# A change to a kernel

A Trainium2 kernel in raw Bass. Each change is traced through the code before it is run; then its result is given, and at the end why.

## The inputs

From the reference program:

~~~python
D_MODEL = 2048
BATCH = 1
SEQ = 256
DEPTH = 1
F32 = jnp.float32
MIX_WIDTH = D_MODEL
N_MIXERS = 4
GROUP_WIDTH = MIX_WIDTH // N_MIXERS
SWA_HEADS = 8
SWA_KV_HEADS = 2
SWA_HEAD_DIM = GROUP_WIDTH // SWA_HEADS
WINDOW = 128
SWA_BLOCK = 128
CONV_CH = GROUP_WIDTH
CONV_WIDTH = 31
MLA_HEADS = 4
MLA_Q_LORA = 512
MLA_KV_LORA = 256
MLA_NOPE = 128
MLA_ROPE = 64
MLA_V = GROUP_WIDTH // MLA_HEADS
MLA_QBLK = 128
ROPE_THETA = 10000.0
SSM_CH = GROUP_WIDTH
SSM_GROUP_IN = 16
SSM_GROUPS = SSM_CH // SSM_GROUP_IN
SSM_STATE = 64
DT_MIN = 0.001
DT_MAX = 0.1
REL_BUCKETS = 32
REL_MAX_DIST = 128
MEM_TOKENS = 256
XA_HEADS = 4
XA_HEAD_DIM = 128
N_EXPERT_GROUPS = 4
EXPERTS_PER_GROUP = 8
N_EXPERTS = N_EXPERT_GROUPS * EXPERTS_PER_GROUP
EXPERT_TOPK = 2
EXPERT_FF = 512
EXPERT_BLOCK = 256
NORM_EPS = 1e-6
NEG_INF = -1e30
IN_WIDTH = sum(IN_SPLITS)
kernel_name = 'hybrid_parallel_heads_hmoe_trunk'
~~~

The reference program's inputs, by name, type and shape:

~~~text
x: float32 [1, 256, 2048]
mem: float32 [1, 256, 2048]
rel_bias: float32 [32, 8]
ln_mix_g: float32 [1, 2048]
w_in: float32 [1, 2048, 3136]
swa_qn_g: float32 [1, 64]
swa_kn_g: float32 [1, 64]
swa_sinks: float32 [1, 8]
conv_dw_w: float32 [1, 31, 512]
conv_dw_b: float32 [1, 512]
conv_ln_g: float32 [1, 512]
conv_ln_b: float32 [1, 512]
conv_pw_w: float32 [1, 512, 512]
conv_pw_b: float32 [1, 512]
mla_qa_g: float32 [1, 512]
mla_kva_g: float32 [1, 256]
mla_wq_b: float32 [1, 512, 768]
mla_wkv_b: float32 [1, 256, 1024]
mla_qn_nope_g: float32 [1, 128]
mla_qn_rope_g: float32 [1, 64]
mla_kn_nope_g: float32 [1, 128]
mla_kn_rope_g: float32 [1, 64]
ssm_a_re: float32 [1, 32, 64]
ssm_a_im: float32 [1, 32, 64]
ssm_log_dt: float32 [1, 32]
ssm_b_re: float32 [1, 32, 64, 16]
ssm_b_im: float32 [1, 32, 64, 16]
ssm_c_re: float32 [1, 32, 16, 64]
ssm_c_im: float32 [1, 32, 16, 64]
ssm_d: float32 [1, 512]
ssm_glu_w: float32 [1, 512, 512]
ssm_glu_b: float32 [1, 512]
mix_out_g: float32 [1, 2048]
w_out: float32 [1, 2048, 2048]
ln_cross_g: float32 [1, 2048]
mem_ln_g: float32 [1, 2048]
xa_wq: float32 [1, 2048, 512]
xa_wk: float32 [1, 2048, 512]
xa_wv: float32 [1, 2048, 512]
xa_qn_g: float32 [1, 128]
xa_kn_g: float32 [1, 128]
xa_wo: float32 [1, 512, 2048]
ln_moe_g: float32 [1, 2048]
moe_w_group: float32 [1, 2048, 4]
moe_b_group: float32 [1, 4]
moe_w_expert: float32 [1, 2048, 32]
moe_b_expert: float32 [1, 32]
moe_w_gate: float32 [1, 32, 2048, 512]
moe_w_up: float32 [1, 32, 2048, 512]
moe_w_down: float32 [1, 32, 512, 2048]
~~~

## The kernel

This version passes the check below. Parts that the changes do not touch are left out, as marked.

~~~python
from contextlib import ExitStack
import numpy as np
import concourse.bass as bass
from concourse import mybir
F32 = mybir.dt.float32
F32R = mybir.dt.float32r
I32 = mybir.dt.int32
U32 = mybir.dt.uint32
ALU = mybir.AluOpType
ACT = mybir.ActivationFunctionType
AX = mybir.AxisListType
P = 128
T = 256
TT = T // P
D = 2048
# ... lines 16 to 29 left out
N_GROUPS, PER_GROUP = 4, 8
N_EXP = N_GROUPS * PER_GROUP
FF = 512
SLOTS = 32
COLS = 4
TABLE = 2 * T // SLOTS + 2
FIRST = 8
MAIN = FIRST + 1
PIECE = 2048
# ... lines 39 to 41 left out
WIDE = 2 * PIECE
PPE = 6
MOE_RING = 10
SLOT_ORDER = (3, 7, 9, 4, 8, 0, 1, 2, 5, 6)
# ... lines 46 to 48 left out
for _n, _w in (("ident", 128), ("eps", 1), ("ones", 128), ("ltri", 128), ("slot", 128), ("rev", 32), ("rev_group", 32),
# ... lines 50 to 57 left out
def constants():
# ... lines 59 to 62 left out
    put("ident", np.eye(P))
# ... lines 64 to 68 left out
    put("slot", np.arange(128)[None, :] % SLOTS + 1)
    put("rev", 64 - np.arange(N_EXP)[None, :])
    put("rev_group", 64 - (np.arange(N_EXP) // PER_GROUP)[None, :])
# ... lines 72 to 90 left out
def task_order():
# ... lines 92 to 103 left out
    t += [f"wo{n}{part}" for n in range(4) for part in ("abcd" if n in SEVEN else "01")]
# ... lines 105 to 111 left out
TASK_NO = {name: i for i, name in enumerate(TASKS)}
# ... lines 113 to 128 left out
PIECE_NO = {key: i for i, key in enumerate(PIECES)}
NP = len(PIECES)
MAIN_ORDER = [SLOT_ORDER[(PPE * FIRST + k) % MOE_RING] for k in range(MOE_RING)]
LOOP_SLOTS = MAIN_ORDER[:PPE]
HEAD_PIECES = PPE * MAIN
HEAD_USES = [len([g for g in range(HEAD_PIECES) if SLOT_ORDER[g % MOE_RING] == i]) for i in range(MOE_RING)]
MAIN_PIECES = PPE * (N_EXP - MAIN)
FLOW = ("sel", "chosen_w", "x_rows", "x_rows_out", "x_cols", "x_cols_out", "pieces_done", "gu_out", "turned", "gate_th",
        "hid_part", "hid", "at_filled", "at_out", "y_out", "mixed", "added")
# ... lines 138 to 149 left out
SEMS = [
    "psum_filled", "psum_drained", "act_order", "dve_order", "pool_order",
    "row0_turned", "ident_in", "const_in", "front_const_in", "bias_in", "x_in0", "x_in1", "params_in", "state_in", "ssm_in", "gain_in", "rows_in", "mem_in", "mem1_in",
    "mem_gain_in", "cross_gain_in", "router_in", "dist_out", "band_in",
    "zeroed", "mean_sq", "root", "xn", "step_size", "lam_in", "lam_out", "ssm_lam", "ssm_b", "ssm_c", "scan_done",
    "conv_part", "conv_sum", "cq_n", "ckv_n", "mq_n", "mkv_n", "sq_n", "mem_sq", "mem_n", "gelu_in", "gelu_th", "gelu",
    "ml_max", "ml_exp", "ml_p", "sl_max", "sl_exp", "sl_p", "glu_o", "kx_n", "og_sq", "og_n", "conv_sq",
    "conv_y", "conv_th", "conv_z", "c_sq", "c_n", "qx_n", "xl_max", "xl_exp", "xl_p", "m_sq", "m_scale", "router_w", "g_parts",
    "g_exp", "choice", "columns", "tables", "sink_in", "sel", "chosen_w", "x_rows", "x_rows_out", "x_cols", "x_cols_out",
    "pieces_done", "gu_out", "turned", "gate_th", "hid_part", "hid", "at_filled", "at_out", "y_out", "mixed", "added",
    "za_half", "wo_half", "wo_t", "wo_s", "wo_free", "wo_add", "row0_mixed", "over_part", "quarter_done", "last_down", "last_out", "last_mixed", "last_added", "last_copied", "stored",
]
def trunk(nc, inp, const_d, bucket_d, out):
    ctx = ExitStack()
    with ctx:
        def sb(name, shape, dt=F32, stack=ctx):
            return stack.enter_context(nc.sbuf_tensor(name, shape, dt))
        s = {n: ctx.enter_context(nc.semaphore(n)) for n in SEMS}
        head = {n: s[n] for n in FLOW}
        main = {n: ctx.enter_context(nc.semaphore(f"main_{n}")) for n in FLOW}
        main_in = [ctx.enter_context(nc.semaphore(f"main_in{i}")) for i in range(MOE_RING)]
        wide_in = [ctx.enter_context(nc.semaphore(f"wide_in{i}")) for i in range(MOE_RING)]
        slot_in = [ctx.enter_context(nc.semaphore(f"slot_in{i}")) for i in range(FRONT_RING)]
        bank = [ctx.enter_context(nc.psum_tensor(f"bank{i}", [P, 512], F32)) for i in range(8)]
# ... lines 174 to 178 left out
        ident = const("ident")
        X = sb("x_tok", [P, TT, D])
        ring = sb("ring", [P, RING * PIECE])
# ... lines 182 to 184 left out
        posm = sb("pos_masked", [P, TT, N_EXP])
        wgt = sb("token_weight", [P, TT, N_EXP])
# ... lines 187 to 213 left out
        scr = ring[:, FRONT_RING * PIECE:RING * PIECE]
# ... lines 215 to 268 left out
        late = sb("late_ring", [P, LATE * PIECE])
        YS = sb("y_slots", [P, 512])
        XGS = sb("x_slots", [P, 512])
        Y = sb("tokens_out", [P, TT, D])
        SEL = sb("select", [P, TT, SLOTS])
        GUS = sb("gate_up", [P, 256])
        XGT = sb("x_gathered", [P, 2, 4, COLS, SLOTS])
# ... lines 276 to 279 left out
        SWT = sb("weight_slots", [P, TT, P])
        TS = sb("token_columns", [P, 2 * TT])
        PD, RS = TS[:, 0:TT], TS[:, TT:2 * TT]
        RT = Y[:, 0, 0:1024]
        WR = Y[:, 0, 1024:1024 + KD * 36].rearrange("p (k n) -> p k n", k=KD)
        RB = Y[:, 1, :]
# ... lines 286 to 289 left out
        rows_bank, cols_bank, gu_bank, turn_bank = others[0:4]
        mix = others[4:7] + [bank[tab_at]]
        turned = turn_bank[:, 0:256].rearrange("p (t c) -> p t c", t=2)
# ... lines 293 to 312 left out
        in_w = inp["w_in"][0].rearrange("(p k) n -> p k n", k=KD)
        def piece_source(key):
# ... lines 315 to 318 left out
            if g in ("xv", "xk", "xq"):
                w = inp[{"xv": "xa_wv", "xk": "xa_wk", "xq": "xa_wq"}[g]][0]
                return w.rearrange("(p k) n -> p k n", k=KD)[:, 4 * q:4 * q + 4, :], 4, 512
            if g in ("glu", "pw"):
                w = inp[{"glu": "ssm_glu_w", "pw": "conv_pw_w"}[g]][0]
                return w.rearrange("(k p) n -> p k n", p=P), 4, 512
            if g == "wqb":
                w = inp["mla_wq_b"][0].rearrange("(p k) n -> p k n", k=4)
                return w[:, :, 384 * q:384 * q + 384], 4, 384
            if g == "wkvb":
                return inp["mla_wkv_b"][0].rearrange("(p k) n -> p k n", k=2), 2, 1024
            if g == "co":
                w = inp["xa_wo"][0].rearrange("(k p) n -> p k n", p=P)
                return w[:, :, 512 * q:512 * q + 512], 4, 512
            n = int(g[2:])
            w = inp["w_out"][0].rearrange("(k p) n -> p k n", p=P)
            return w[:, 4 * q:4 * q + 4, 512 * n:512 * n + 512], 4, 512
        def piece_view(key):
            _, k, n = piece_source(key)
            a = (PIECE_NO[key] % FRONT_RING) * PIECE
            return ring[:, a:a + k * n].rearrange("p (k n) -> p k n", k=k)
        def moe_source(e, q):
            if q < 4:
                w = inp["moe_w_up" if q % 2 else "moe_w_gate"][0].rearrange("e (p k) n -> p e k n", k=KD)
                return w[:, e, 8 * (q // 2):8 * (q // 2) + 8, :]
            w = inp["moe_w_down"][0].rearrange("e (h p k) n -> p e h k n", p=P, k=2)
            return w[:, e, q - 4, :, :]
        def moe_slot(i):
            if i < RING // 2:
                return ring[:, i * WIDE:i * WIDE + WIDE]
            a = (i - RING // 2) * WIDE
            return late[:, a:a + WIDE]
        def shape4(ap, q):
# ... lines 352 to 360 stand in the diff
            def sp_load(dst, src, sem):
                sp.dma_start(dst, src).then_inc(s[sem], 16)
            def expert(g):
                j, q, i = g // PPE, g % PPE, SLOT_ORDER[g % MOE_RING]
                sp.dma_start(shape4(moe_slot(i), q), moe_source(j, q)).then_inc(wide_in[i], 16)
            def first(*places):
                for place in places:
                    expert_half(SLOT_ORDER.index(place // 2), place % 2)
            def expert_half(g, h):
                j, q, i = g // PPE, g % PPE, SLOT_ORDER[g % MOE_RING]
                n = 4 if q < 4 else 1
                sp.dma_start(moe_slot(i)[:, PIECE * h:PIECE * h + PIECE].rearrange("p (k n) -> p k n", k=n),
                             moe_source(j, q)[:, n * h:n * h + n, :]).then_inc(wide_in[i], 16)
            sp.dma_start(X[:, 0, :], inp["x"][0, 0:P, :]).then_inc(s["x_in0"], 16)
            sp.dma_start(X[:, 1, :], inp["x"][0, P:T, :]).then_inc(s["x_in1"], 16)
            for i, key in enumerate(PIECES):
                if i >= FRONT_RING:
                    g, q = PIECES[i - FRONT_RING]
                    if g == "za" and q < 2:
                        sp.wait_ge(s["za_half"], 1)
                    elif g == "wo0" and q in WO_ORDER[0:2]:
                        sp.wait_ge(s["wo_half"], 1)
                    elif g in [f"wo{n}" for n in SEVEN]:
                        if q in (PAIRS[0][0], PAIRS[1][0]):
                            sp.wait_ge(s["wo_free"], SEVEN.index(int(g[2])) + 1)
# ... lines 386 to 391 left out
                if key == ("u", 3):
                    sp.dma_start(KF[:, :], const_d[:, N_KEPT:N_CONST]).then_inc(s["front_const_in"], 16)
                    for c, name in enumerate(("ssm_b_re", "ssm_b_im")):
                        sp_load(b_raw[:, c, :].rearrange("p (j i) -> p j i", i=16),
                             inp[name][0].rearrange("(j g) n i -> (g n) j i", g=2), "ssm_in")
                    for c, name in enumerate(("ssm_c_re", "ssm_c_im")):
                        sp_load(c_raw[:, c, 0:256].rearrange("p (j n) -> p j n", j=4),
                             inp[name][0].rearrange("(j g) o n -> (g o) j n", g=8), "ssm_in")
# ... lines 400 to 402 left out
                    sp.dma_start(XN[:, :], inp["mem"][0, 0:P, :]).then_inc(s["mem_in"], 16)
                    sp.dma_start(GB[:, :], inp["mem_ln_g"].to_broadcast([P, D])).then_inc(s["mem_gain_in"], 16)
                if key == ("cq", 0):
                    wait_filled(sp, "ssmC1")
                    sp.dma_start(XNO, inp["mem"][0, P:T, :]).then_inc(s["mem1_in"], 16)
# ... lines 408 to 413 left out
                if key == ("wo1", PAIRS[0][1]):
                    wait_filled(sp, "mo1")
                    sp.dma_start(GB2, inp["ln_cross_g"].to_broadcast([P, D])).then_inc(s["cross_gain_in"], 16)
                if key == ("co", 1):
                    wait_filled(sp, "wo3d")
                    for a, b, name in ((0, 4, "moe_w_group"), (4, 36, "moe_w_expert")):
                        sp.dma_start(WR[:, :, a:b], inp[name][0].rearrange("(k p) n -> p k n", p=P)).then_inc(
# ... lines 421 to 437 left out
            for h in range(2):
                if h == 0:
                    sp.wait_ge(s["quarter_done"], 1)
                else:
                    sp.wait_ge(head["pieces_done"], 2)
                for g in range(SPLIT):
                    expert_half(MOE_RING + g, h)
            for g in range(MOE_RING + SPLIT, HEAD_PIECES):
                sp.wait_ge(head["pieces_done"], g - MOE_RING + 1)
# ... lines 447 to 457 stand in the diff
                sp.wait_ge(head["pieces_done"], HEAD_PIECES - MOE_RING + g - PPE + 1)
                main_expert(g)
            sp.wait_ge(s["tables"], 1)
            n_reg = sp.value_load(n_blk[0:1, 0:1], min_val=2, max_val=TABLE)
            with sp.Fori(1, n_reg) as i:
                e = sp.value_load(blk_e[0:1, bass.ds(i, 1)], min_val=0, max_val=N_EXP - 1)
                for q in range(PPE):
                    sp.wait_ge(head["pieces_done"], tally(i, PPE, q + 1))
                    slot = LOOP_SLOTS[q]
                    sp.dma_start(moe_slot(slot).rearrange("p (e k n) -> p e k n", e=1, k=8 if q < 4 else 2),
                                 moe_source(bass.ds(e, 1), q)).then_inc(wide_in[slot], 16)
            for g in range(MOE_RING, MAIN_PIECES):
# ... lines 470 to 477 stand in the diff
            sp.wait_ge(s["stored"], 16 * TT * COLS)
        @block.gpsimd
        def _(pool):
            def load(dst, src, sem):
                pool.dma_start(dst, src).then_inc(s[sem], 16)
            load(VR[0:TAPS, 0:P], inp["conv_dw_w"][0].rearrange("w (k p) -> (w k) p", p=P), "params_in")
            for name, n in ROW_SIZE[:12]:
                load(VR[ROW[name]:ROW[name] + n, P:2 * P], inp[name][0].rearrange("(k p) -> k p", p=P), "params_in")
            for name in ("swa_qn_g", "swa_kn_g"):
                for i in range(2):
                    load(VR[ROW[name]:ROW[name] + 1, P + 64 * i:P + 64 * i + 64], inp[name], "params_in")
            load(VR[0:N_BUCKET, 256:264], inp["rel_bias"], "bias_in")
            load(VR[0:N_BUCKET + 1, 264:264 + BIAS_W], bucket_d, "bias_in")
            o = 0
            for name, n in (("swa_sinks", 8), ("mla_qn_rope_g", 64), ("mla_kn_rope_g", 64), ("moe_b_group", 4),
                            ("moe_b_expert", 32)):
                load(BC[:, o:o + n], inp[name].to_broadcast([P, n]), "rows_in")
                o += n
            load(GL[:, 0:4], inp["mla_qa_g"][0].rearrange("(p k) -> p k", k=4), "rows_in")
            load(GL[:, 4:6], inp["mla_kva_g"][0].rearrange("(p k) -> p k", k=2), "rows_in")
            load(GK[:, :], inp["ln_moe_g"][0].rearrange("(p k) -> p k", k=KD), "rows_in")
        @block.tensor
        def _(pe):
# ... lines 501 to 512 left out
            def transposes(name, ins, parts=P, cols=P):
                b = fill(name, cols=len(ins) * cols, parts=parts)
                for i, a in enumerate(ins):
                    mm = pe.transpose(b[:, cols * i:cols * i + cols], a, ident[0:a.shape[0], 0:a.shape[0]])
# ... lines 517 to 521 left out
            def token_major(name, pieces, lhs, tt, n, cols, at=0):
                b = fill(name, cols=cols)
                chunks = [(key, c) for key in pieces for c in range(piece_source(key)[1])]
                for i, (key, c) in enumerate(chunks):
# ... lines 526 to 531 left out
            def feature_major(name, pieces, rhs, first, n, between=None):
                if between is None:
# ... lines 534 to 538 left out
                for f in range(2):
                    if f and between is not None:
# ... lines 541 to 543 left out
                    for i, (key, c) in enumerate(chunks):
# ... lines 545 to 548 left out
                        if name == "za1" and f == 1 and i == 7:
                            mm.then_inc(s["za_half"], 1)
# ... lines 551 to 561 left out
            def c_products(half):
                b = fill(f"y{half}")
                for f in range(2):
                    pe.wait_ge(s["scan_done"], 4 * half + 2 * f + 2)
                    for q in range(4):
                        for c in range(2):
                            mm = pe.matmul(b[32 * q:32 * q + 32, T * f:T * f + T],
                                           CL[:, c, 2 * half + f, 32 * q:32 * q + 32], XS[:, c, 4 * f + q],
# ... lines 570 to 591 left out
            pe.transpose(b[:, 0:TAPS], VR[0:TAPS, 0:P], ident[0:TAPS, 0:TAPS])
            filled(pe.transpose(b[:, TAPS:TAPS + NROW], VR[0:NROW, P:2 * P], ident[0:NROW, 0:NROW]))
# ... lines 594 to 661 left out
            def window_scores(name, n, places):
# ... lines 663 to 666 left out
                for i, at in enumerate(places):
                    h = HEAD_AT[at]
                    r = slice(64 * (h % 2), 64 * (h % 2) + 64)
# ... lines 670 to 729 left out
            def latent_scores(name, n, heads):
                w = P * (n + 1)
                b = fill(name, cols=len(heads) * w)
                for i, h in enumerate(heads):
                    q = slice(P * n, P * n + P)
# ... lines 735 to 772 left out
            def mix_out(n, tt, places, b):
                for i in places:
# ... lines 775 to 780 left out
                    if tt == 1 and i == 1:
                        mm.then_inc(s["wo_half"], 1)
# ... lines 783 to 787 left out
            def mix_out_seven(n):
# ... lines 789 to 792 left out
                def weights(side, half):
                    def chunk(j):
# ... lines 795 to 797 left out
                        return piece_view(key)[:, j % 4, T * half:T * half + T]
                    return chunk
                def sums(w, need):
                    def chunk(j):
                        if j % 4 == 0:
                            pe.wait_ge(s["wo_s"], 8 * at + 4 * (j // 4) + need)
                        return w[:, j, :]
                    return chunk
                def thirds(j):
                    if j % 4 == 0:
                        pe.wait_ge(s["wo_s"], 8 * at + 4 * (j // 4) + 3)
# ... lines 809 to 811 left out
                a, b, c, d = (fill(f"wo{n}{part}") for part in "abcd")
                product(a[:, 0:T], rows(0, 0), weights(0, 0))
                product(b[:, 0:T], rows(1, 0), weights(1, 0))
                pe.wait_ge(s["wo_t"], 8)
                filled(product(a[:, T:2 * T], turned_sum(1), sums(s2, 2)))
                if n < 3:
                    product(d[:, T:2 * T], turned_sum(2), thirds).then_inc(s["wo_free"], 1)
                pe.wait_ge(s["wo_s"], 8 * at + 8)
                filled(product(b[:, T:2 * T], turned_sum(3), weights(1, 1)))
                filled(product(c[:, 0:T], turned_sum(0), sums(s1, 1)))
                if n == 3:
                    product(d[:, T:2 * T], turned_sum(2), thirds).then_inc(s["wo_free"], 1)
# ... lines 824 to 839 left out
            def cross_query(half):
                b = bank[TASK_NO["xq1"] % 8]
                for q in (2 * half, 2 * half + 1):
# ... lines 843 to 933 left out
            def gather(f, b, tts=range(TT)):
                for tt in tts:
                    pe.wait_ge(f["sel"], tally(b, 2, tt + 1))
                    for c in range(COLS):
                        mm = pe.matmul(rows_bank[SLOTS * c:SLOTS * c + SLOTS, :], SEL[:, tt, :],
# ... lines 939 to 942 left out
            def keep_busy(n):
                for _ in range(n):
                    pe.matmul(gu_bank[:, 0:256], ident, X[:, 0, 0:256], start=True, stop=True)
# ... lines 946 to 954 left out
            def turn_rows(f, b):
                pe.wait_ge(f["x_rows_out"], tally(b, 1, 1))
                for k in range(4):
                    mm = pe.transpose(cols_bank[:, P * k:P * k + P], XGS[:, P * k:P * k + P], ident)
                mm.then_inc(f["x_cols"], 1)
            def gate_up(f, b, i, at, arrived_at, slots):
                if i == 0:
                    pe.wait_ge(f["x_cols_out"], tally(b, 1, 1))
                    pe.wait_ge(f["gu_out"], tally(b, 1, 0))
                if i % 2 == 0:
                    for slot in slots:
                        pe.wait_ge(*arrived_at(slot))
                pieces = [moe_slot(slot) for slot in slots]
                for k in range(4 * i, 4 * i + 4):
                    for c in range(COLS):
                        a = FF * (k % 8) + 256 * (c % 2)
                        mm = pe.matmul(gu_bank[SLOTS * c:SLOTS * c + SLOTS, 0:256], XGT[:, at, k % 4, k // 4, :],
                                       pieces[c // 2][:, a:a + 256], start=k == 0, stop=k == KD - 1)
                if f is head and isinstance(b, int) and b + i == 0:
                    mm.then_inc(s["quarter_done"], 1)
                if i % 2:
                    mm.then_inc(f["pieces_done"], 2)
            def turn_weights(f, b):
                pe.wait_ge(f["chosen_w"], tally(b, 2, 2))
                pe.wait_ge(f["hid"], tally(b, 1, 0))
                for tt in range(TT):
                    mm = pe.transpose(turn_bank[:, 256 + P * tt:256 + P * tt + P], SW[:, tt, :], ident)
                mm.then_inc(f["at_filled"], 1)
            def turn_hidden(f, b):
                pe.wait_ge(f["at_out"], tally(b, 1, 1))
                pe.wait_ge(f["gu_out"], tally(b, 1, 1))
                for t in range(2):
                    mm = pe.transpose(turn_bank[:, P * t:P * t + P], GUS[:, :].rearrange("p (f t) -> p t f", t=2)[:, t, :], ident)
                mm.then_inc(f["turned"], 1)
            def hidden_chunk(k):
                return HID[:, k % 2, SLOTS * (k // 2):SLOTS * (k // 2) + SLOTS]
            def down(f, b, arrived_at, slots):
                pe.wait_ge(f["hid"], tally(b, 1, 1))
                for k in range(4):
                    if k % 2 == 0:
                        pe.wait_ge(*arrived_at(slots[k // 2]))
                    w = moe_slot(slots[k // 2])[:, PIECE * (k % 2):PIECE * (k % 2) + PIECE]
                    for c in range(COLS):
                        mm = pe.matmul(rows_bank[SLOTS * c:SLOTS * c + SLOTS, :], hidden_chunk(k),
                                       w[:, 512 * c:512 * c + 512], start=k == 0, stop=k == 3)
                    if k % 2:
                        mm.then_inc(f["pieces_done"], 1)
            def combine(f, b, tt):
                if tt == 0:
                    pe.wait_ge(f["y_out"], tally(b, 1, 1))
                    pe.wait_ge(f["at_out"], tally(b, 1, 1))
                pe.wait_ge(f["added"], tally(b, 2, tt))
                for c in range(COLS):
# ... lines 1008 to 1039 stand in the diff
            turn_rows(head, 0)
            keep_busy(1)
            def arrived_first(g):
                slot = SLOT_ORDER[g % MOE_RING]
                return wide_in[slot], 16 * (g // MOE_RING + 2) + (16 if g >= MOE_RING and g % MOE_RING < SPLIT else 0)
            def straight(f, j, last, place, arrived_at):
                if f is head and j == 0:
                    for i in range(3):
# ... lines 1048 to 1051 left out
                        gate_up(f, j, i, 0, arrived_at, place[2 * (i // 2):2 * (i // 2) + 2])
                    gather(f, 1)
                    turn_weights(f, j)
                    gate_up(f, j, 3, 0, arrived_at, place[2:4])
                    turn_rows(f, 1)
                    turn_hidden(f, j)
                    return
                gate_up(f, j, 0, j % 2, arrived_at, place[0:2])
                if f is head and j == 1:
                    wait_task(pe, "tab")
# ... lines 1062 to 1067 stand in the diff
                if j < last:
                    turn_rows(f, j + 1)
                if j:
                    combine(f, j - 1, 1)
                turn_weights(f, j)
                gate_up(f, j, 3, j % 2, arrived_at, place[2:4])
                turn_hidden(f, j)
            for j in range(FIRST):
                place = [SLOT_ORDER[(PPE * j + q) % MOE_RING] for q in range(PPE)]
                def arrived_head(slot, j=j, place=place):
                    return arrived_first(PPE * j + place.index(slot))
                straight(head, j, FIRST - 1, place, arrived_head)
                down(head, j, arrived_head, place[4:6])
            for tt in range(TT):
                combine(head, FIRST - 1, tt)
            n_reg = pe.value_load(n_blk[0:1, 0:1], min_val=2, max_val=TABLE)
            with pe.Fori(1, n_reg) as i:
                def arrived_late(slot):
                    return wide_in[slot], i * 16 + 16 * HEAD_USES[slot] + (16 if slot in SLOT_ORDER[:SPLIT] else 0)
                gather(head, i)
                turn_rows(head, i)
                for n in range(4):
                    if n == 3:
                        turn_weights(head, i)
                    gate_up(head, i, n, 1, arrived_late, LOOP_SLOTS[2 * (n // 2):2 * (n // 2) + 2])
                turn_hidden(head, i)
                down(head, i, arrived_late, LOOP_SLOTS[4:6])
                for tt in range(TT):
                    combine(head, i, tt)
            pe.wait_ge(head["added"], tally(n_reg, 2, 0))
            gather(main, 0)
            turn_rows(main, 0)
# ... lines 1100 to 1119 stand in the diff
            task = [0]
            act.dma_start(K[:, 0:N_FIRST], const_d[:, 0:N_FIRST]).then_inc(s["ident_in"], 16)
            act.dma_start(GM[:, :], inp["ln_mix_g"][0].rearrange("(p k) -> p k", k=KD)).then_inc(s["gain_in"], 16)
            for r, name in enumerate(("ssm_a_re", "ssm_a_im")):
                act.dma_start(SR[:, r, :], inp[name][0].rearrange("(j g) n -> j (g n)", g=2)).then_inc(s["state_in"], 16)
            act.dma_start(SM[0:SSM_TILES, 0:2], inp["ssm_log_dt"][0].rearrange("(j g) -> j g", g=2)).then_inc(
                s["state_in"], 16)
            def drain(name, dst, view=None, cols=512, parts=P, func=ACT.Copy, scale=1.0, bias=None):
# ... lines 1128 to 1130 left out
                src = src if view is None else view(src)
                task[0] += 1
                if bias is None:
# ... lines 1134 to 1137 left out
            def drain_parts(name, parts):
# ... lines 1139 to 1142 left out
                for i, (dst, src, kw) in enumerate(parts):
# ... lines 1144 to 1177 left out
            for q in range(4):
                act.wait_ge(s["psum_filled"], q + 1)
                for k in range(4):
                    nc.scalar.activation(HT[:, 4 * q + k, 0:P], bank[q][:, P * k:P * k + P], ACT.Copy,
# ... lines 1182 to 1243 left out
            for tt in range(TT):
                drain_parts(f"cqT{tt}", [(CQT[:, k, P * tt:P * tt + P], lambda b, k=k: b[:, P * k:P * k + P],
                                          dict(func=ACT.Copy, scale=GL[:, k:k + 1])) for k in range(4)])
            drain_parts("ckvT", [(CKVT[:, k, :], lambda b, k=k: b[:, T * k:T * k + T],
                                  dict(func=ACT.Copy, scale=GL[:, 4 + k:5 + k])) for k in range(2)])
# ... lines 1249 to 1317 left out
            act.wait_ge(s["row0_mixed"], 1)
# ... lines 1319 to 1343 left out
            def quarter_square(n, c):
                wait_task(act, f"co{c}{n}")
                st.link(nc.scalar.activation(XGS[:, :], X[:, n, 512 * c:512 * c + 512], ACT.Square,
# ... lines 1347 to 1352 left out
            def group_exps(tt):
                act.wait_ge(s["g_parts"], tt + 1)
                part = RB[:, 8 * tt:8 * tt + 8]
                nc.scalar.activation(part[:, 0:4], part[:, 0:4], ACT.Exp, accum_out=part[:, 6:7]).then_inc(s["g_exp"], 1)
                nc.scalar.activation(part[:, 4:5], part[:, 4:5], ACT.Exp).then_inc(s["g_exp"], 1)
# ... lines 1358 to 1395 left out
            def drain_rows(f, b):
                act.wait_ge(f["x_rows"], tally(b, 1, 1))
                act.wait_ge(f["x_cols"], tally(b, 1, 0))
                nc.scalar.activation(XGS[:, :], rows_bank[:, :], ACT.Copy).then_inc(f["x_rows_out"], 1)
            def block_middle(f, b):
                act.wait_ge(f["at_filled"], tally(b, 1, 1))
                act.wait_ge(f["mixed"], tally(b, 2, 0))
                nc.scalar.activation(flat(SWT[:, :, :]), turn_bank[:, 256:512], ACT.Copy).then_inc(f["at_out"], 1)
                act.wait_ge(f["pieces_done"], tally(b, PPE, 4))
                nc.scalar.activation(GUS[:, :], gu_bank[:, 0:256], ACT.Copy).then_inc(f["gu_out"], 1)
                act.wait_ge(f["turned"], tally(b, 1, 1))
                nc.scalar.activation(TH[:, :, :], gate_t, ACT.Tanh, scale=0.5).then_inc(f["gate_th"], 1)
            def block_end(f, b):
                act.wait_ge(f["pieces_done"], tally(b, PPE, PPE))
                nc.scalar.activation(YS[:, :], rows_bank[:, :], ACT.Copy).then_inc(f["y_out"], 1)
# ... lines 1411 to 1423 left out
                block_end(head, i)
            act.wait_ge(head["mixed"], tally(n_reg, 2, 0))
            drain_rows(main, 0)
            last = N_EXP - MAIN - 1
            for j in range(last + 1):
                if j < last:
                    drain_rows(main, j + 1)
# ... lines 1431 to 1443 stand in the diff
            link = st.link
            v = nc.vector
            def bc(ap, shape):
                return ap.to_broadcast(shape)
            def rsqrt(r):
                a, y, w = (SM[:, o:o + r] for o in (160, 176, 192))
                link(v.tensor_scalar(w.bitcast(I32), a.bitcast(I32), 1, None, ALU.arith_shift_right))
# ... lines 1451 to 1456 left out
            def root_column(at, rest=None):
                a, y, w = SM[:, 160:161], SM[:, 176:177], SM[:, 192:193]
                if rest is None:
# ... lines 1460 to 1563 left out
            for c, part in enumerate((cos1, sin1)):
                link(v.tensor_copy(UNIT[:, c, :, 0:1], part.unsqueeze(2)))
# ... lines 1566 to 1570 left out
            for half in range(2):
                r = mag[:, HALF * half:HALF * half + HALF].unsqueeze(2)
                for c in range(2):
                    link(v.tensor_copy(DECAY[:, half, c], bc(r, [P, HALF, CHUNK])))
                link(v.memset(DECAY[:, half, :, :, 0], 0.0))
# ... lines 1576 to 1580 left out
            def turn_states(half, g, out, back, sem=None):
                sh = [P, 4, CHUNKS, CHUNK]
                tiles = slice(HALF * half + 4 * g, HALF * half + 4 * g + 4)
# ... lines 1584 to 1592 left out
            def scan_half(half):
                tiles = slice(HALF * half, HALF * half + HALF)
                for g in range(2):
                    wait_task(dve, f"bu{HALF * half + 4 * g + 3}")
                    turn_states(half, g, ALU.add, ALU.subtract)
                decay = DECAY[:, half].rearrange("p c j k -> p (c j k)")
# ... lines 1599 to 1606 left out
                for g in range(2):
                    turn_states(half, g, ALU.subtract, ALU.add, "scan_done")
# ... lines 1609 to 1700 left out
            def group_square(g, squares, total=None):
                o = OT[:, 4 * g:4 * g + 4, :]
                link(v.tensor_tensor(squares, o, o, ALU.mult), None if total is not None else "og_sq")
# ... lines 1704 to 1805 left out
                link(v.tensor_tensor(t1, hi[:, :, P:T], lo[:, :, P:T], ALU.add), "wo_t")
                link(v.tensor_tensor(t2, t1, hi[:, :, 0:P], ALU.subtract), "wo_t")
                link(v.tensor_tensor(t3, hi[:, :, 0:P], hi[:, :, P:T], ALU.subtract), "wo_t")
                link(v.tensor_tensor(t4, lo[:, :, 0:P], t2, ALU.subtract), "wo_t")
# ... lines 1810 to 1816 left out
                    link(v.tensor_tensor(s1, hi[:, :, T:2 * T], hi[:, :, 0:T], ALU.subtract), "wo_s")
                    link(v.tensor_tensor(s2, lo[:, :, T:2 * T], s1, ALU.subtract), "wo_s")
                else:
                    link(v.tensor_tensor(hi[:, :, T:2 * T], lo[:, :, T:2 * T], hi[:, :, T:2 * T], ALU.subtract), "wo_s")
                    link(v.tensor_tensor(s4, lo[:, :, 0:T], s2, ALU.subtract), "wo_s")
# ... lines 1822 to 1831 left out
            def add_first(n):
# ... lines 1833 to 1835 left out
                v.tensor_tensor(x0, x0, b[:, :], ALU.add).then_inc(s["wo_add"], 1)
                v.tensor_tensor(halves(x1), halves(x1), twice(b[:, 0:T]), ALU.add).then_inc(s["wo_add"], 1)
                dve.wait_ge(s["wo_add"], at + 1)
                v.tensor_tensor(x01, x01, b[:, 0:T], ALU.add).then_inc(s["wo_add"], 1)
                dve.wait_ge(s["wo_add"], at + 2)
                v.tensor_tensor(halves(x1), halves(x1), twice(b[:, T:2 * T]), ALU.add).then_inc(s["psum_drained"], 1)
            def add_row(n):
# ... lines 1843 to 1845 left out
                dve.wait_ge(s["wo_add"], at + 3)
# ... lines 1847 to 1849 left out
                v.tensor_tensor(x, x, c[:, 0:T], ALU.add).then_inc(s["row0_mixed" if n == 3 else "wo_add"], 1)
                x = tokens(n, 1, T, 2 * T)
                v.tensor_tensor(x, x, c[:, 0:T], ALU.add).then_inc(s["psum_drained"], 1)
            def add_last(n):
                b = part_filled(f"wo{n}d")
                at = 5 * SEVEN.index(n) + 4
                if n < 3:
                    dve.wait_ge(s["wo_add"], at)
                    at += 1
                x1, x = tokens(n, 1, 0, 2 * T), tokens(n, 1, 0, T)
                v.tensor_tensor(x1, x1, b[:, :], ALU.add).then_inc(s["wo_add"], 1)
                dve.wait_ge(s["wo_add"], at)
# ... lines 1862 to 1909 left out
            place = [16]
            def take(n):
                place[0] += n
                return RB[:, place[0] - n:place[0]]
# ... lines 1914 to 1920 left out
            def choose(tt):
                groups, experts = RL[:, tt, 0:4], RL[:, tt, 4:36]
                g_top, g_at = first_best(groups, N_GROUPS)
                in_g, rest = take(N_EXP), take(N_EXP)
                link(v.tensor_scalar(in_g, const("rev_group"), g_at, NEG, ALU.not_equal, ALU.mult))
                link(v.tensor_tensor(in_g, in_g, experts, ALU.add))
                tops, marks = [], [take(N_EXP) for _ in range(2)]
                for k, x in enumerate((in_g, rest)):
                    top, at = first_best(x, N_EXP)
# ... lines 1930 to 1935 left out
            def group_parts(tt, g_top, tops):
                part = RB[:, 8 * tt:8 * tt + 8]
                link(v.tensor_scalar(part[:, 0:4], RL[:, tt, 0:4], g_top, None, ALU.subtract))
                link(v.tensor_tensor(part[:, 4:5], tops[1], tops[0], ALU.subtract), "g_parts")
# ... lines 1940 to 1945 left out
            def token_weights(tt, marks):
                dve.wait_ge(s["g_exp"], 2 * tt + 2)
                part = RB[:, 8 * tt:8 * tt + 8]
                p1, w2, t = take(1), take(1), take(N_EXP)
                link(v.tensor_scalar(p1, part[:, 4:5], 1.0, part[:, 6:7], ALU.add, ALU.mult))
                link(v.reciprocal(p1, p1))
                link(v.tensor_scalar(p1, p1, 0.5, None, ALU.mult))
                link(v.tensor_tensor(w2, p1, part[:, 4:5], ALU.mult))
                link(v.tensor_scalar(t, marks[1], w2, None, ALU.mult))
                link(v.scalar_tensor_tensor(wgt[:, tt, :], marks[0], p1, t, ALU.mult, ALU.add))
            slot = const("slot")
            def select(f, b, e, tt):
                if b:
                    dve.wait_ge(f["x_rows"], b)
                v.tensor_scalar(SEL[:, tt, :], slot[:, 0:SLOTS], posm[:, tt, e:e + 1], RS[:, tt:tt + 1],
                                ALU.is_equal, ALU.mult).then_inc(f["sel"], 1)
            def weigh(f, b, e):
                if b:
                    dve.wait_ge(f["at_filled"], b)
                for tt in range(TT):
                    v.tensor_scalar(SW[:, tt, :], slot, posm[:, tt, e:e + 1], wgt[:, tt, e:e + 1], ALU.is_equal,
# ... lines 1967 to 2005 left out
            gain = bc(GK[:, :].rearrange("p (c k) -> p k c", c=COLS).unsqueeze(3), [P, 4, COLS, SLOTS])
            def drain_cols(f, b, at):
                dve.wait_ge(f["x_cols"], tally(b, 1, 1))
                v.tensor_tensor(XGT[:, at, :, :, :], cols_bank[:, :].rearrange("p (k c s) -> p k c s", k=4, c=COLS), gain,
# ... lines 2010 to 2013 left out
            nb, cum = take(N_EXP), take(N_EXP)
            link(v.tensor_scalar(nb, cnt, float(SLOTS), None, ALU.is_gt))
            for m in range(2, T // SLOTS):
                link(v.scalar_tensor_tensor(nb, cnt, float(m * SLOTS), nb, ALU.is_gt, ALU.add))
            link(v.tensor_tensor_scan(cum, const("ones")[:, 0:N_EXP], nb, 0.0, ALU.mult, ALU.add))
            link(v.tensor_scalar(n_blk[:, :], cum[0:1, N_EXP - 1:N_EXP], 2.0, None, ALU.add))
            be, before, after, started = take(1), take(1), take(1), take(N_EXP)
            link(v.tensor_scalar(started, cum, const("extra"), None, ALU.is_le))
            link(v.tensor_reduce(be, started, AX.X, ALU.add))
            link(v.tensor_scalar(after, be, float(N_EXP), float(MAIN - N_EXP), ALU.is_ge, ALU.mult))
# ... lines 2024 to 2029 left out
            assert place[0] <= D
            link(v.tensor_scalar(RT[:, 360:360 + TABLE], ident[:, 0:TABLE], be, None, ALU.mult))
            link(v.tensor_scalar(RT[:, 360 + TABLE:360 + 2 * TABLE], ident[:, 0:TABLE], before, None, ALU.mult),
                 "columns")
            wait_task(dve, "tab")
            link(v.tensor_scalar(blk_e[:, :], RT[0:1, 480:480 + TABLE], float(N_EXP - 1), None, ALU.min))
            link(v.tensor_scalar(off[:, :], RT[:, 480 + TABLE:480 + 2 * TABLE], float(SLOTS), None, ALU.mult), "tables")
# ... lines 2037 to 2041 left out
            def add(f, b, tt, first=False):
                dve.wait_ge(f["mixed"], tally(b, 2, tt + 1))
                for c in range(COLS):
                    y = Y[:, tt, 512 * c:512 * c + 512]
                    x = X[:, tt, 512 * c:512 * c + 512] if first else y
                    ins = v.tensor_tensor(y, x, mix[c][:, :], ALU.add)
                ins.then_inc(f["added"], 1)
# ... lines 2049 to 2064 left out
            with dve.Fori(1, n_reg) as i:
                e = dve.value_load(blk_e[0:1, bass.ds(i - 1, 1)], min_val=0, max_val=N_EXP - 1)
# ... lines 2067 to 2069 left out
                for tt in range(TT):
                    v.tensor_scalar(PD[:, tt:tt + 1], posm[:, tt, bass.ds(e, 1)], at, None,
                                    ALU.subtract).then_inc(s["over_part"], 1)
                dve.wait_ge(s["over_part"], i * 2)
                for tt in range(TT):
                    v.tensor_scalar(SEL[:, tt, :], slot[:, 0:SLOTS], PD[:, tt:tt + 1], RS[:, tt:tt + 1], ALU.is_equal,
                                    ALU.mult).then_inc(head["sel"], 1)
                for tt in range(TT):
                    v.tensor_scalar(SW[:, tt, :], slot, PD[:, tt:tt + 1], wgt[:, tt, bass.ds(e, 1)], ALU.is_equal,
# ... lines 2079 to 2085 left out
            for tt in range(TT):
                select(main, 0, MAIN, tt)
            weigh(main, 0, MAIN)
            drain_cols(main, 0, 0)
            last = N_EXP - MAIN - 1
            for j in range(last + 1):
                if j < last:
                    for tt in range(TT):
                        select(main, j + 1, MAIN + j + 1, tt)
                if j:
                    add(main, j - 1, 0)
                if j < last:
                    drain_cols(main, j + 1, (j + 1) % 2)
                if j:
                    add(main, j - 1, 1)
# ... lines 2101 to 2110 stand in the diff
        'ssm_b_re', 'ssm_b_im', 'ssm_c_re', 'ssm_c_im', 'ssm_d', 'ssm_glu_w', 'ssm_glu_b', 'mix_out_g', 'w_out',
        'ln_cross_g', 'mem_ln_g', 'xa_wq', 'xa_wk', 'xa_wv', 'xa_qn_g', 'xa_kn_g', 'xa_wo', 'ln_moe_g',
        'moe_w_group', 'moe_b_group', 'moe_w_expert', 'moe_b_expert', 'moe_w_gate', 'moe_w_up', 'moe_w_down']
def kernel(**inputs):
    import concourse.bacc as _bacc
    from concourse.bass_utils import run_bass_kernel_spmd as _run
    nc = _bacc.Bacc("TRN2", target_bir_lowering=False, num_devices=1)
# ... lines 2118 to 2130 left out
~~~

## The check

Each version is built for the chip and then run in the instruction-level simulator with its race detector on. The run must end, and the outputs must be finite and agree with the reference within bounds. A version can fail by a data race, a semaphore race, a deadlock, NaN or inf, wrong values, a read of memory that it has not written, or a refusal by the build. The simulator fills memory that was never written with NaN and refuses most reads of bytes that still belong to an earlier tile. The race detector takes semaphore waits and drains, with what follows from them, as order. Queue order serves between TensorE's matmuls and transposes, except in the row-tile case below; on another engine it does not order a compute instruction's write after an earlier compute instruction's read, whatever the distance. It also counts as data races, when nothing orders them, two engines on one PSUM bank and 32-partition quadrant, reads included; two matmuls from different row tiles of one tiling mode into one bank and quadrant; and two Pool instructions in which different Q7 cores both read or both write the same 16 partitions, the cores being counted from each operand's start partition. A wait on an engine's compute instruction covers its earlier compute instructions. Most reads of SBUF or PSUM bytes last written under another tensor's name are refused, padding included.

## Change 1, to the kernel above

~~~diff
--- before.py
+++ after.py
@@ -352,9 +352,9 @@
             return ap.rearrange("p (k n) -> p k n", k=8 if q < 4 else 2)
         def tally(b, per, more):
             return per * b + more if isinstance(b, int) else b * per + (per * (FIRST - 1) + more)
-        last_rows = [rows_bank, turn_bank]
-        last_y = [YS, XGS]
-        last_kept = [cols_bank, gu_bank]
+        last_rows = [rows_bank, turn_bank, rows_bank]
+        last_y = [YS, XGS, YS]
+        last_kept = {2: [cols_bank, gu_bank], 3: [mix[0], mix[1]]}
         block = ctx.enter_context(nc.Block())
         @block.sync
         def _(sp):
@@ -447,11 +447,18 @@
                 expert(g)
             def main_expert(g):
                 j, q, i = MAIN + g // PPE, g % PPE, MAIN_ORDER[g % MOE_RING]
-                if j == N_EXP - 1 and q >= 4:
+                if j == N_EXP - 1 and q == 4:
                     w = inp["moe_w_down"][0].rearrange("e (h p k) n -> p e h k n", p=P, k=2)
                     for h in range(2):
                         sp.dma_start(moe_slot(i)[:, PIECE * h:PIECE * h + PIECE].rearrange("p (k n) -> p k n", k=2),
-                                     w[:, j, h, :, 1024 * (q - 4):1024 * (q - 4) + 1024]).then_inc(main_in[i], 16)
+                                     w[:, j, h, :, 0:1024]).then_inc(main_in[i], 16)
+                elif j == N_EXP - 1 and q == 5:
+                    w = inp["moe_w_down"][0].rearrange("e (h p k) n -> p e h k n", p=P, k=2)
+                    for c in range(2):
+                        for h in range(2):
+                            a = PIECE * c + PIECE // 2 * h
+                            sp.dma_start(moe_slot(i)[:, a:a + PIECE // 2].rearrange("p (k n) -> p k n", k=2),
+                                         w[:, j, h, :, 1024 + 512 * c:1536 + 512 * c]).then_inc(main_in[i], 16)
                 else:
                     sp.dma_start(shape4(moe_slot(i), q), moe_source(j, q)).then_inc(main_in[i], 16)
             for g in range(PPE, MOE_RING):
@@ -470,8 +477,8 @@
                 sp.wait_ge(main["pieces_done"], g - MOE_RING + 1)
                 main_expert(g)
             for name, n, tt, c in (("last_added", 1, 0, 0), ("last_added", 2, 0, 1), ("last_added", 3, 1, 0),
-                                   ("last_added", 4, 1, 1), ("last_added", 5, 0, 2), ("last_copied", 1, 1, 2),
-                                   ("last_added", 6, 0, 3), ("last_copied", 2, 1, 3)):
+                                   ("last_added", 4, 1, 1), ("last_copied", 1, 0, 2), ("last_copied", 2, 1, 2),
+                                   ("last_copied", 3, 1, 3), ("last_added", 5, 0, 3)):
                 sp.wait_ge(s[name], n)
                 sp.dma_start(out[0, P * tt:P * tt + P, 512 * c:512 * c + 512],
                              Y[:, tt, 512 * c:512 * c + 512]).then_inc(s["stored"], 16)
@@ -1008,32 +1015,46 @@
                     r = slice(SLOTS * c, SLOTS * c + SLOTS)
                     mm = pe.matmul(mix[c][:, :], SWT[r, tt, :], YS[r, :], start=True, stop=True)
                 mm.then_inc(f["mixed"], 1)
-            def last_down(h, arrived_at, slot):
-                if h == 0:
+            def last_down(n, arrived_at, slot):
+                if n == 0:
                     pe.wait_ge(main["hid"], N_EXP - MAIN)
-                pe.wait_ge(*arrived_at(slot))
-                w = moe_slot(slot).rearrange("p (k n) -> p k n", k=4)
-                for k in range(2):
-                    for c in range(2):
-                        for half in range(2):
-                            r = SLOTS * (2 * c + half)
-                            mm = pe.matmul(last_rows[h][r:r + SLOTS, :], hidden_chunk(2 * half + k),
-                                           w[:, 2 * half + k, 512 * c:512 * c + 512], start=k == 0, stop=k == 1)
+                pe.wait_ge(*arrived_at(slot, n))
+                if n == 0:
+                    w = moe_slot(slot).rearrange("p (k n) -> p k n", k=4)
+                    for k in range(2):
+                        for c in range(2):
+                            for half in range(2):
+                                r = SLOTS * (2 * c + half)
+                                mm = pe.matmul(last_rows[0][r:r + SLOTS, :], hidden_chunk(2 * half + k),
+                                               w[:, 2 * half + k, 512 * c:512 * c + 512], start=k == 0, stop=k == 1)
+                else:
+                    if n == 2:
+                        pe.wait_ge(s["last_out"], 1)
+                    w = moe_slot(slot)[:, PIECE * (n - 1):PIECE * n].rearrange("p (k n) -> p k n", k=4)
+                    for k in range(4):
+                        mm = pe.matmul(last_rows[n][SLOTS * k:SLOTS * k + SLOTS, :], hidden_chunk(k), w[:, k, :],
+                                       start=True, stop=True)
                 mm.then_inc(s["last_down"], 1)
-            def keep_token_columns():
-                pe.wait_ge(main["added"], 2 * (N_EXP - MAIN - 1))
-                for c in range(2):
-                    pe.matmul(last_kept[c][:, :], ident, Y[:, 1, 512 * (2 + c):512 * (2 + c) + 512], start=True, stop=False)
-            def last_combine(h):
-                pe.wait_ge(s["last_out"], h + 1)
+            def keep_token_columns(c):
+                if c == 2:
+                    pe.wait_ge(main["added"], 2 * (N_EXP - MAIN - 1))
+                else:
+                    pe.wait_ge(s["last_added"], 2)
                 for tt in range(TT):
-                    if h == 1 and tt == 0:
-                        pe.wait_ge(s["last_added"], 2)
-                    for c in range(2):
-                        r = slice(2 * SLOTS * c, 2 * SLOTS * c + 2 * SLOTS)
-                        kept = h == 1 and tt == 1
-                        b = last_kept[c] if kept else mix[TT * tt + c]
-                        pe.matmul(b[:, :], SWT[r, tt, :], last_y[h][r, :], start=not kept,
+                    if c == 2 or tt == 1:
+                        pe.matmul(last_kept[c][tt][:, :], ident, Y[:, tt, 512 * c:512 * c + 512], start=True, stop=False)
+            def last_combine(n):
+                pe.wait_ge(s["last_out"], n + 1)
+                for tt in range(TT):
+                    if n == 0:
+                        for c in range(2):
+                            r = slice(2 * SLOTS * c, 2 * SLOTS * c + 2 * SLOTS)
+                            pe.matmul(mix[2 * c + tt][:, :], SWT[r, tt, :], last_y[0][r, :], start=True,
+                                      stop=True).then_inc(s["last_mixed"], 1)
+                    else:
+                        kept = n == 1 or tt == 1
+                        b = last_kept[n + 1][tt]
+                        pe.matmul(b[:, :], SWT[:, tt, :], last_y[n][:, :], start=not kept,
                                   stop=True).then_inc(s["last_mixed"], 1)
             gather(head, 0, (1,))
             keep_busy(1)
@@ -1062,6 +1083,13 @@
                 if j:
                     combine(f, j - 1, 0)
                 gate_up(f, j, 1, j % 2, arrived_at, place[0:2])
+                if f is main and j == last:
+                    combine(f, j - 1, 1)
+                    turn_weights(f, j)
+                    gate_up(f, j, 2, j % 2, arrived_at, place[2:4])
+                    gate_up(f, j, 3, j % 2, arrived_at, place[2:4])
+                    turn_hidden(f, j)
+                    return
                 if j < last:
                     gather(f, j + 1)
                 gate_up(f, j, 2, j % 2, arrived_at, place[2:4])
@@ -1100,20 +1128,23 @@
             last = N_EXP - MAIN - 1
             for j in range(last + 1):
                 place = [MAIN_ORDER[(PPE * j + q) % MOE_RING] for q in range(PPE)]
-                def arrived_main(slot, j=j, place=place):
+                def arrived_main(slot, part=1, j=j, place=place):
                     if j == 0:
                         return wide_in[slot], n_reg * 16 + 16 * HEAD_USES[slot] + (16 if slot in SLOT_ORDER[:SPLIT] else 0)
                     g = PPE * j + place.index(slot)
                     uses = len([a for a in range(PPE, g + 1) if a % MOE_RING == g % MOE_RING])
-                    return main_in[slot], 16 * uses + (16 if g >= MAIN_PIECES - 2 else 0)
+                    return main_in[slot], 16 * uses + (0, 16, 48)[(g >= MAIN_PIECES - 2) + (g == MAIN_PIECES - 1 and part == 2)]
                 straight(main, j, last, place, arrived_main)
                 if j < last:
                     down(main, j, arrived_main, place[4:6])
-            keep_token_columns()
-            for h in range(2):
-                last_down(h, arrived_main, place[4 + h])
-            for h in range(2):
-                last_combine(h)
+            keep_token_columns(2)
+            last_down(0, arrived_main, place[4])
+            last_down(1, arrived_main, place[5])
+            last_combine(0)
+            last_combine(1)
+            keep_token_columns(3)
+            last_down(2, arrived_main, place[5])
+            last_combine(2)
         @block.scalar
         def _(act):
             st = Steps(act, "act_order")
@@ -1431,13 +1462,21 @@
                 block_middle(main, j)
                 if j < last:
                     block_end(main, j)
-            for h in range(2):
-                act.wait_ge(s["last_down"], h + 1)
-                nc.scalar.activation(last_y[h][:, :], last_rows[h][:, :], ACT.Copy).then_inc(s["last_out"], 1)
-            for c in range(2):
-                act.wait_ge(s["last_mixed"], 3 * TT + c + 1)
-                nc.scalar.activation(Y[:, 1, 512 * (2 + c):512 * (2 + c) + 512], last_kept[c][:, :],
+            def last_rows_out(n):
+                act.wait_ge(s["last_down"], n + 1)
+                if n == 2:
+                    act.wait_ge(s["last_mixed"], 4)
+                nc.scalar.activation(last_y[n][:, :], last_rows[n][:, :], ACT.Copy).then_inc(s["last_out"], 1)
+            def last_copy(c, tt, mixed):
+                act.wait_ge(s["last_mixed"], mixed)
+                nc.scalar.activation(Y[:, tt, 512 * c:512 * c + 512], last_kept[c][tt][:, :],
                                      ACT.Copy).then_inc(s["last_copied"], 1)
+            last_rows_out(0)
+            last_rows_out(1)
+            last_copy(2, 0, 5)
+            last_copy(2, 1, 6)
+            last_rows_out(2)
+            last_copy(3, 1, 8)
         @block.vector
         def _(dve):
             st = Steps(dve, "dve_order")
@@ -2101,10 +2140,11 @@
                 hidden(main, j)
                 if j < last:
                     weigh(main, j + 1, MAIN + j + 1)
-            for n, (tt, c) in enumerate(((0, 0), (0, 1), (1, 0), (1, 1), (0, 2), (0, 3))):
-                dve.wait_ge(s["last_mixed"], n + 1)
+            for n, (tt, c) in enumerate(((0, 0), (0, 1), (1, 0), (1, 1), (0, 3))):
+                dve.wait_ge(s["last_mixed"], n + 1 if c < 2 else 7)
                 y = Y[:, tt, 512 * c:512 * c + 512]
-                v.tensor_tensor(y, y, mix[TT * tt + c % 2][:, :], ALU.add).then_inc(s["last_added"], 1)
+                b = mix[2 * c + tt] if c < 2 else last_kept[3][0]
+                v.tensor_tensor(y, y, b[:, :], ALU.add).then_inc(s["last_added"], 1)
 _INS = ['x', 'mem', 'rel_bias', 'ln_mix_g', 'w_in', 'swa_qn_g', 'swa_kn_g', 'swa_sinks', 'conv_dw_w', 'conv_dw_b',
         'conv_ln_g', 'conv_ln_b', 'conv_pw_w', 'conv_pw_b', 'mla_qa_g', 'mla_kva_g', 'mla_wq_b', 'mla_wkv_b',
         'mla_qn_nope_g', 'mla_qn_rope_g', 'mla_kn_nope_g', 'mla_kn_rope_g', 'ssm_a_re', 'ssm_a_im', 'ssm_log_dt',
~~~

### Trace

1. The diff, hunk by hunk.
   - Tables: `last_rows` and `last_y` gain a third entry (rows_bank, YS). `last_kept` becomes {2: cols_bank, gu_bank; 3: mix[0], mix[1]}.
   - `main_expert`: the last expert's q=5 piece is now four DMAs, all on one `main_in[i]`.
   - SP stores: the waits on `last_added` and `last_copied` are reordered.
   - PE helpers: `last_down` runs for n=0..2. `keep_token_columns(c)` and `last_combine(n)` use cols, gu, mix, rows and turn banks.
   - `straight`: an early-return path for main with j == last.
   - `arrived_main`: a `part` argument, adding 0, 16 or 48.
   - PE tail order: keep 2, down 0, down 1, combine 0, combine 1, keep 3, down 2, combine 2.
   - ACT tail: three row drains and three copies into Y.
   - DVE tail: five adds, with mix indexed `2 * c + tt`.

2. Layout of the last piece. MAIN = 9, so last = 22 and MAIN_PIECES = 138. The q=4 piece is g=136 and the q=5 piece is g=137. Each q=5 DMA writes columns `a = 2048c + 1024h`, k=2 by 512. PE views `PIECE * (n - 1):PIECE * n` as 4 by 512, so row 2h+k' pairs with `hidden_chunk(2h+k')`, as `down` pairs them. The c=1 half starts at 2048 and ends at 4096, the slot's width. The values and bounds agree.

3. Arrival counts. For g=136 the uses are 6, 16, ..., 136, which is 14. The first 13 loads give 208 and the last two DMAs give 32, so the final value is 240. `last_down(0)` passes part 0 and waits for 16*14+16 = 240, the full total. That one closes.

4. For g=137, uses 7, 17, ..., 137 are again 14. Thirteen earlier loads give 208 and the four DMAs bring the final value to 272. `last_down(1)` waits for 224+16 = 240 and `last_down(2)` for 224+48 = 272. Question: does 240 mean that the two c=0 DMAs landed?
   SP issues all four with nothing between them but `.then_inc(main_in[i], 16)`. No wait separates c=0 from c=1, so all four may be in flight. The Trainium skill's DMA page says that completion is not FIFO per issuing engine, and that with two DMAs in flight on one semaphore a wait can pass before the earlier has landed, because the later one's engine completions fill the count. The 32 needed above 208 can come from c=1 DMAs, or from a mixture of all four.
   Nothing else that PE waits for covers these loads: `hid` and `added` concern other engines' work. So the wait at 240 can be met by different increments, and the matmul `w[:, k, :]` may read columns 0:2048 of the slot before they land.

5. Is the intermediate wait saved by an earlier count? The preceding load into this slot, g=127, is consumed before g=137 is issued, since SP waits for `pieces_done` of g-9 = 128. So 208 is settled, but the split of the last 64 is not. By contrast, the old two-DMA form waited for its whole total, as step 3 does. The suspicion stands.

6. Early return in `straight`, j=22. `combine(f, 21, 1)` needs `added` 43, which is DVE's add(21, 0) after `mixed` 43, already issued by `combine(f, 21, 0)`. `turn_weights` needs `chosen_w` from `weigh(main, 22)`, issued in DVE trip 21, and `hid` 22. ACT's `block_middle` needs `mixed` 44, now issued earlier than gate_up 2. There is no cycle.

7. keep_token_columns(2) waits for `added` 44. That covers DVE's read of cols_bank in `drain_cols(main, 22, 0)`, which is issued in trip 21. gu_bank's ACT read is covered by `gu_out` in `turn_hidden`. Both banks start with start=True over the whole bank, and `last_combine(1)` adds with start=False as SWT[:, tt] by XGS. The four 32-row partial sums per slot are summed by the repeated `slot` constant. Values agree, and Y[:, 0] and Y[:, 1] were settled by `added`.

8. last_combine(0) writes mix0 (tt 0, c 0), mix2 (0, 1), mix1 (1, 0), mix3 (1, 1), giving `last_mixed` 1 to 4. DVE's adds take (0,0) from mix0, (0,1) from mix2, (1,0) from mix1, (1,1) from mix3, waiting for 1 to 4. Indices match.

9. keep_token_columns(3) waits only for `last_added` 2, then writes `last_kept[3][1]` = mix[1] with start=True. Question: has DVE finished with mix[1]? Its reader is the third add, (tt 1, c 0), which raises `last_added` to 3. A value of 2 means only mix0 and mix2 have been read. The preceding PE waits are on `last_out`, raised by ACT, which waits only for `last_down` and `last_mixed`. So PE's write and DVE's read of mix[1] are unordered on the same bank and quadrants: a data race. Under the old index `TT * tt + c`, two adds freed mix0 and mix1; the new index broke that.

10. Remaining places. rows_bank is reused in `last_down(2)` after `last_out` 1, ACT's drain. YS is rewritten by ACT after `last_mixed` 4, which covers `last_combine(0)`'s reads. turn_bank is written after `hid` 23, as before. mix[0] in `last_combine(2)` is free because `last_added` 2 covers the first add. DVE's fifth add waits for 7 and ACT's copy for 8.
    SP's store waits: `last_copied` 1, 2, 3 are (0,2), (1,2), (1,3) and `last_added` 5 is (0,3), in the order ACT and DVE raise them. Eight stores still meet `16 * TT * COLS`.
    Deadlock: PE keep 3 needs DVE's second add, which needs `last_mixed` 2. ACT's `last_copy(2, 1, 6)` needs `last_combine(1)`, issued before keep 3. No cycle.

11. Weighing. There are two faults, neither depending on an unseen line. The partial wait at 240 in `last_down(1)` is met first, since PE reaches it before `last_combine(0)` and before keep 3 touches mix[1]. It is met on every schedule, because four unordered DMAs share the semaphore and the wait asks for half of their increments. The mix[1] race comes later on PE and would be reported as a data race if the detector let the semaphore wait through; the slot bytes read after the partial wait point the same way. The forecast is a semaphore race at the wait for part 1 of the last down-projection piece, with a data race as the runner-up.

Verdict before the run: it fails with a semaphore race (chance of passing: 3 in 100).

### Result

The version failed with a semaphore race.

~~~text
SemaphoreRace: PE (I-6341) waits for semaphore $225 main_in0 >= 240, which can be met by SP (I-650) (incremented it to 224), SP (I-651) (incremented it to 240) and also by SP (I-652) (incremented it to 256), SP (I-653) (incremented it to 272): on hardware the wait may pass after either.
~~~

## Trying a fix

Step 4 found it: PE I-6341 is `last_down(1)`'s wait, SP I-650/651 the c=0 DMAs, I-652/653 the c=1 pair, all on `main_in0`. Each half needs its own settled counter; `wide_in[0]` is idle by then. Step 9's `mix[1]` race is also real: PE needs `last_added` 3.

~~~diff
--- before.py
+++ after.py
@@ -459,5 +459,5 @@
                             a = PIECE * c + PIECE // 2 * h
                             sp.dma_start(moe_slot(i)[:, a:a + PIECE // 2].rearrange("p (k n) -> p k n", k=2),
-                                         w[:, j, h, :, 1024 + 512 * c:1536 + 512 * c]).then_inc(main_in[i], 16)
+                                         w[:, j, h, :, 1024 + 512 * c:1536 + 512 * c]).then_inc((main_in, wide_in)[c][i], 16)
                 else:
                     sp.dma_start(shape4(moe_slot(i), q), moe_source(j, q)).then_inc(main_in[i], 16)
@@ -1040,5 +1040,5 @@
                     pe.wait_ge(main["added"], 2 * (N_EXP - MAIN - 1))
                 else:
-                    pe.wait_ge(s["last_added"], 2)
+                    pe.wait_ge(s["last_added"], 3)
                 for tt in range(TT):
                     if c == 2 or tt == 1:
@@ -1134,5 +1134,7 @@
                     g = PPE * j + place.index(slot)
                     uses = len([a for a in range(PPE, g + 1) if a % MOE_RING == g % MOE_RING])
-                    return main_in[slot], 16 * uses + (0, 16, 48)[(g >= MAIN_PIECES - 2) + (g == MAIN_PIECES - 1 and part == 2)]
+                    if part == 2:
+                        return wide_in[slot], 16 * HEAD_USES[slot] + 48 + (16 if slot in SLOT_ORDER[:SPLIT] else 0)
+                    return main_in[slot], 16 * uses + (16 if g >= MAIN_PIECES - 2 else 0)
                 straight(main, j, last, place, arrived_main)
                 if j < last:
~~~

`main_in0` now ends at 208 + 32 = 240, so part 1 waits for its whole total. Slot 0 is outside `LOOP_SLOTS`, so `wide_in[0]` stands at 16 * 6 plus any split 16, and the c=1 pair adds 32, which is what part 2 waits for. The risk is that head total, since some loads are left out; `arrived_first` supports it. `last_added` 3 needs only `last_mixed` 3, so no cycle arises. Chance of passing: 88 in 100.

The patched version passed the check.

The pass confirms that part 1 waits for a full total and that the count assumed for `wide_in[0]`, which leaned on left-out loads, fits; the patched version was not run on a chip. The patch cures the fault and keeps both halves' separate use. It also makes `keep_token_columns(3)` wait for the third add. No run tested that hunk alone, so its need rests on the code.

## Why change 1 failed

The rule is in the Trainium skill's DMA page: with two DMAs in flight on one semaphore, a wait can pass before the earlier data has landed. Before the change the two DMAs of that piece shared a semaphore too, but PE waited for both together, so no partial total was asked for. By that page a chip could be harmed too, through stale weights; it was not run there.

The trace in hindsight. Step 4 decided it, on step 3's way of counting, and the result settles the doubt of steps 4 and 5. Step 1 is loose in two places: it gives the rows and turn banks to `keep_token_columns` and `last_combine`, but `last_down` writes them; and only the first four DVE adds index `mix` by `2 * c + tt`, while the fifth takes `last_kept[3][0]`, which is `mix[0]`. The second fault, step 9's write to mix[1] after only `last_added` 2, was never reported, so no run confirms it. By the code it is real: the third add may still be reading mix[1]. The patched version lacks it, since PE now waits for that add.

To carry over. When one load is split so that its first part can be used early, check that no wait asks for a partial total of DMAs in flight together on one semaphore; give a part that is awaited alone its own semaphore, or an existing one whose earlier counts are all settled, or else order the later part's increments after that wait or after the increments that it counts.
